# A change to a kernel

A Trainium2 kernel in raw Bass. Each change is traced through the code before it is run; then its result is given, and at the end why.

## The inputs

From the reference program:

~~~python
D_MODEL = 1024
BATCH = 1
SEQ = 256
DEPTH = 2
N_MIXERS = 2
N_ATTN_LAYERS = (DEPTH + 1) // 2
N_GDN_LAYERS = DEPTH // 2
D_FF = 2816
NORM_EPS = 1e-6
ATTN_Q_HEADS = 16
ATTN_KV_HEADS = 4
ATTN_HEAD_DIM = 64
ATTN_GROUP = ATTN_Q_HEADS // ATTN_KV_HEADS
WINDOW = 128
ATTN_BLOCK = 128
ROPE_DIM = ATTN_HEAD_DIM // 4
ROPE_THETA = 500000.0
ATTN_Q_W = ATTN_Q_HEADS * ATTN_HEAD_DIM
ATTN_KV_W = ATTN_KV_HEADS * ATTN_HEAD_DIM
ATTN_IN = ATTN_Q_W + 2 * ATTN_KV_W
GDN_HEADS = 8
GDN_DK = 128
GDN_DV = 128
GDN_CONV = 4
GDN_CHUNK = 64
GDN_QK_W = GDN_HEADS * GDN_DK
GDN_V_W = GDN_HEADS * GDN_DV
GDN_CONV_W = 2 * GDN_QK_W + GDN_V_W
GDN_IN = GDN_CONV_W + GDN_V_W + 2 * GDN_HEADS
kernel_name = "hybrid_swa_sink_gdn_macaron"
_drawn_inputs = setup_inputs
def setup_inputs(seed: int = 0) -> dict:
    key = jax.random.key(seed)
    ks = jax.random.split(key, 24)
    f32 = jnp.float32
    def nrm(k, shape, fan_in):
        return jax.random.normal(k, shape, f32) * (fan_in ** -0.5)
    def gain(k, shape):
        return 1.0 + 0.05 * jax.random.normal(k, shape, f32)
    x = jax.random.normal(ks[0], (BATCH, SEQ, D_MODEL), f32)
    positions = (jnp.arange(SEQ, dtype=jnp.int32)[None, :]
                 + jax.random.randint(ks[1], (BATCH, 1), 0, 4096, dtype=jnp.int32))
    dt = jnp.exp(jax.random.uniform(ks[17], (N_GDN_LAYERS, GDN_HEADS), f32, np.log(1e-3), np.log(1e-1)))
    return {
        "x": x,
        "positions": positions,
        "ffn1_norm": gain(ks[2], (DEPTH, D_MODEL)),
        "ffn1_w_gate_up": nrm(ks[3], (DEPTH, D_MODEL, 2 * D_FF), D_MODEL),
        "ffn1_w_down": nrm(ks[4], (DEPTH, D_FF, D_MODEL), D_FF),
        "mix_norm": gain(ks[5], (DEPTH, D_MODEL)),
        "ffn2_norm": gain(ks[6], (DEPTH, D_MODEL)),
        "ffn2_w_gate_up": nrm(ks[7], (DEPTH, D_MODEL, 2 * D_FF), D_MODEL),
        "ffn2_w_down": nrm(ks[8], (DEPTH, D_FF, D_MODEL), D_FF),
        "attn_w_in": nrm(ks[9], (N_ATTN_LAYERS, D_MODEL, ATTN_IN), D_MODEL),
        "attn_b_in": 0.02 * jax.random.normal(ks[10], (N_ATTN_LAYERS, ATTN_IN), f32),
        "attn_sinks": jax.random.normal(ks[11], (N_ATTN_LAYERS, ATTN_Q_HEADS), f32),
        "attn_w_out": nrm(ks[12], (N_ATTN_LAYERS, ATTN_Q_W, D_MODEL), ATTN_Q_W),
        "attn_b_out": 0.02 * jax.random.normal(ks[13], (N_ATTN_LAYERS, D_MODEL), f32),
        "gdn_w_in": nrm(ks[14], (N_GDN_LAYERS, D_MODEL, GDN_IN), D_MODEL),
        "gdn_conv_w": nrm(ks[15], (N_GDN_LAYERS, GDN_CONV, GDN_CONV_W), GDN_CONV),
        "gdn_A_log": jnp.log(jax.random.uniform(ks[16], (N_GDN_LAYERS, GDN_HEADS), f32, 1.0, 16.0)),
        "gdn_dt_bias": dt + jnp.log(-jnp.expm1(-dt)),
        "gdn_norm_w": gain(ks[18], (N_GDN_LAYERS, GDN_DV)),
        "gdn_w_out": nrm(ks[19], (N_GDN_LAYERS, GDN_V_W, D_MODEL), GDN_V_W),
        "final_norm": gain(ks[20], (D_MODEL,)),
    }
def setup_inputs(seed=0):
    import zlib
    import numpy as np
    out = dict(_drawn_inputs(seed))
    spreads = {}
    factors = {'gdn_norm_w': 2.681}
    for name, (base, spread) in spreads.items():
        noise = np.random.default_rng([zlib.crc32(name.encode()), seed]).standard_normal(out[name].shape)
        drawn = base * np.exp(spread * noise) if base else spread * noise
        out[name] = __import__('jax').numpy.asarray(drawn.astype(out[name].dtype))
    for name, factor in factors.items():
        out[name] = (out[name] * factor).astype(out[name].dtype)
    return out
~~~

## The kernel

This version passes the check below. Parts that the changes do not touch are left out, as marked.

~~~python
from contextlib import ExitStack
import numpy as np
import concourse.bass as bass
from concourse import mybir
ALU = mybir.AluOpType
ACT = mybir.ActivationFunctionType
F32 = mybir.dt.float32
F32R = mybir.dt.float32r
BF16 = mybir.dt.bfloat16
I32 = mybir.dt.int32
AX = mybir.AxisListType.X
P = 128
D = 1024
SEQ = 256
TT = SEQ // P
KT = D // P
DFF = 2816
FC = 256
NCH = DFF // FC
EPS = 1e-6
BANK = 512
# ... lines 22 to 27 stand in the diff
THETA = 500000.0
MASKED = -1e30
# ... lines 30 to 32 left out
CONV = 4
# ... lines 34 to 55 left out
NORM_ROWS, CONV_ROWS = 2 * 3 * KT, CONV * 3 * D // P
def norm_col(e, kt):
    return (e % 3) * 2 * KT + (e // 3) * KT + kt
def quarters(e):
    if e == 6:
        return [(t, half) for t in range(TT) for half in range(2)]
    return [(t, half) for half in range(2) for t in range(TT)]
# ... lines 63 to 112 left out
def build(nc, x, positions, ffn1_norm, ffn1_w_gate_up, ffn1_w_down, mix_norm, ffn2_norm,
# ... lines 114 to 117 left out
    with ctx:
        def sb(name, shape, dt=F32, where=ctx):
            return where.enter_context(nc.sbuf_tensor(name, shape, dt))
        def sem(name):
            return ctx.enter_context(nc.semaphore(name))
# ... lines 123 to 125 left out
        xT_hi, xT_lo = xT[:, :, 0, :], xT[:, :, 1, :]
        w_raw = [sb(f"w_raw{i}", [P, UNIT]) for i in range(RING)]
        w_hi = [sb(f"w_hi{i}", [P, UNIT], F32R) for i in range(RING)]
        w_lo = [sb(f"w_lo{i}", [P, UNIT], F32R) for i in range(RING)]
        y_sb = sb("y_sb", [P, TT, D])
        ident = sb("ident", [P, P])
        rstd_rows = sb("rstd_rows", [P, TT, P])
        norm_cols = sb("norm_cols", [P, NORM_ROWS])
# ... lines 134 to 142 left out
        with ExitStack() as ffn_mem:
            hT_hi = sb("hT_hi", [P, DFF // P * SEQ], F32R, ffn_mem)
            hT_lo = sb("hT_lo", [P, DFF // P * SEQ], F32R, ffn_mem)
            silu_g = [sb(f"silu_g{i}", [P, TT, FC], F32, ffn_mem) for i in range(2)]
# ... lines 147 to 152 stand in the diff
            b_in = sb("b_in", [P, 3 * BANK], F32, att_mem)
            b_out = sb("b_out", [P, D], F32, att_mem)
# ... lines 155 to 180 left out
        with ExitStack() as gdn_mem:
# ... lines 182 to 209 left out
                XT = [sb(f"XT{t}", [P, HG, P], F32, late) for t in range(TT)]
            AT = [y_sb[:, t, D // 2:D].rearrange("p (h n) -> p h n", h=HG) for t in range(TT)]
            X_of = [[X[t], Lm[t]] for t in range(TT)]
        bank = [ctx.enter_context(nc.psum_tensor(f"bank{i}", [P, BANK], F32)) for i in range(8)]
        FIRST_BANKS = [4, 0, 1, 3]
        ENTER_BANKS = {0: (4, 6), 1: (4, 2), 2: (4, 2), 3: (4, 6), 5: (4, 2)}
        FIRST_CHUNK = [(2, 3), (6, 7), (2, 3), (6, 7)]
        CHUNKS = [[(6, 7, 0, 1), (2, 3, 4, 5)], [(0, 1, 2, 3), (4, 5, 6, 7)],
                  [(6, 7, 0, 1), (2, 3, 4, 5)], [(0, 1, 2, 3), (4, 5, 6, 7)]]
        ACC = [(6, 7), (0, 1)]
# ... lines 220 to 222 left out
        def enter_bank(e, n, j):
            t, half = quarters(e)[n]
            if e == E_GDN:
                return bank[((4, 5), (6, 0), (4, 4), (5, 5))[n][j // 2]][:, j * P:(j + 1) * P]
            if e == 0 and n == 0:
                return bank[FIRST_BANKS[j]][:, 0:P]
            return bank[ENTER_BANKS[e][t] + half][:, j * P:(j + 1) * P]
        def chunk_banks(f, j):
# ... lines 231 to 238 stand in the diff
        split_ready = sem("split_ready")
        unit_done = sem("unit_done")
        x_loaded = [[sem(f"x_loaded{t}_{half}") for half in range(2)] for t in range(TT)]
        rows_loaded = sem("rows_loaded")
        conv_loaded = sem("conv_loaded")
        ident_ready = sem("ident_ready")
        cols_psum = sem("cols_psum")
        cols_ready = sem("cols_ready")
        conv_cols_ready = sem("conv_cols_ready")
# ... lines 248 to 255 stand in the diff
        ssq_ready = sem("ssq_ready")
# ... lines 257 to 366 left out
        def wait_split(eng, u0, i=0):
            eng.wait_ge(split_ready, u0 + 1 + 4 * i)
# ... lines 369 to 389 left out
        def raw_wait(u0, i):
            return 32 * (u0 // RING + (0 if u0 % RING < FIRST else 1)) + 32 * i
        @block.sync
        def _(sp):
# ... lines 394 to 399 stand in the diff
            def gate_up(u0, i, w, kh, c):
# ... lines 401 to 403 left out
            def first_part(u0, j):
                v = ffn1_w_gate_up[0].rearrange("(h t p) (g c n) -> h t c p g n", h=2, t=4, p=P, g=2, c=NCH)
                sp.dma_start(w_raw[u0][:, j * BANK:(j + 1) * BANK].rearrange("p (g n) -> p g n", g=2),
                             v[u0 % 2, j, u0 // 2]).then_inc(part_loaded[u0][j], 16)
# ... lines 408 to 428 left out
            def load_x(t, half):
                at = slice(half * BANK, (half + 1) * BANK)
                sp.dma_start(x_sb[:, t, at], x[0, t * P:(t + 1) * P, at]).then_inc(x_loaded[t][half], 16)
            def load_R(g):
                if g:
                    sp.wait_ge(g_fill, FILLS_G * (g - 1) + FILL_O + TT)
                else:
                    sp.wait_ge(cum_stored, 16)
                for t in range(TT):
                    r = cum_dram[t * GH + HG * g:t * GH + HG * (g + 1), :].rearrange("(o h) n -> o (h n)", o=1)
                    sp.dma_start(Lm[t][:].rearrange("p h n -> p (h n)"),
                                 r.broadcast_to([P, HG * P])).then_inc(R_loaded[t], 16)
# ... lines 441 to 448 stand in the diff
            first_part(1, 1)
            load_x(1, 1)
            first_part(1, 2)
            first_part(1, 3)
            for j in range(4):
                first_part(2, j)
# ... lines 455 to 471 left out
            for t in range(TT):
                for half in range(2):
                    at = slice(half * BANK, (half + 1) * BANK)
                    if (t, half) != (1, 0):
                        sp.wait_ge(y_ready[t][half], 1)
                        sp.dma_start(out[0, t * P:(t + 1) * P, at], y_sb[:, t, at]).then_inc(out_stored, 16)
            sp.wait_ge(out_stored, 16 * 2 * TT)
        @block.gpsimd
        def _(pool):
# ... lines 481 to 488 left out
            pool.wait_ge(unit_done, U_ATT)
# ... lines 490 to 526 left out
            pool.wait_ge(unit_done, U_GDN)
# ... lines 528 to 600 left out
        def _(act):
            def split_hi(u0, i=0):
                act.wait_ge(raw_loaded[u0 % RING], raw_wait(u0, i))
                if u0 >= RING:
                    act.wait_ge(unit_done, u0 - RING + 1 + 4 * i)
                act.activation(w_hi[u0 % RING][:], w_raw[u0 % RING][:], ACT.Copy).then_inc(hi_ready, 1)
            def parts_hi(u0):
                for j in range(4):
                    act.wait_ge(part_loaded[u0][j], 16)
# ... lines 610 to 615 stand in the diff
                act.wait_ge(unit_done, u0 - RING + 1)
                at = slice(j * BANK, (j + 1) * BANK)
                act.activation(w_hi[u0 % RING][:, at], w_raw[u0 % RING][:, at], ACT.Copy).then_inc(
                    piece_hi if j < 3 else hi_ready, 1)
            def square(e, t, src, junk):
                act.activation(junk, src, ACT.Square, accum_out=ssq[:, t:t + 1]).then_inc(ssq_ready, 1)
            def root(n, cols=slice(0, TT)):
                act.wait_ge(inv_ready, n)
                act.activation(rstd[:, cols], inv_ms[:, cols], ACT.Sqrt).then_inc(rstd_ready, 1)
            def enter_hi(e, ns=range(4)):
                for n in ns:
                    t, half = quarters(e)[n]
                    act.wait_ge(xT_psum, 4 * e + n + 1)
                    for j in range(4):
                        kt = 4 * half + j
                        z = act.activation(xT_hi[:, kt, t * P:(t + 1) * P], enter_bank(e, n, j), ACT.Copy,
                                           scale=norm_cols[:, norm_col(e, kt):norm_col(e, kt) + 1])
# ... lines 633 to 639 stand in the diff
                for t in range(TT):
                    act.activation(silu_g[0][:, t, :], bank[FIRST_CHUNK[f][t]][:, 0:FC], ACT.Silu,
                                   scale=rstd[:, t:t + 1]).then_inc(silu_ready, 1)
                split_hi(u + 4)
                split_hi(u + 5)
            def first_hT_hi(f):
                act.wait_ge(rows_psum, ROWS_FFN[f])
                act.activation(rstd_rows[:], bank[FIRST_CHUNK[f][0]][:, 0:TT * P].rearrange("p (t n) -> p t n", t=TT),
                               ACT.Copy).then_inc(rows_ready, 1)
                act.wait_ge(hT_psum, f + 1)
                act.activation(hT_hi[:, 0:BANK], bank[4][:], ACT.Copy).then_inc(hT_hi_ready, 1)
            def gate_chunk(f, j, i):
                u, n, banks = U_FFN[f] + 2 * j, (NCH - 1) * f + j, chunk_banks(f, j)
                act.wait_ge(unit_done, u + 2 + 4 * i)
# ... lines 654 to 661 left out
                act.activation(silu_g[j % 2][:], silu_g[j % 2][:], ACT.Silu).then_inc(g_silu, 1)
                split_hi(u + 5, i)
                act.wait_ge(h_cols, n + 2 * i)
                act.activation(hT_hi[:, bass.ds((j + 2 * i) * BANK, BANK)],
                               h_row[j % 2][:].rearrange("p m n -> p (m n)"), ACT.Copy).then_inc(hT_hi_ready, 1)
# ... lines 667 to 673 stand in the diff
                else:
                    enter_hi(e)
                for t in range(TT):
                    square(e, t, x_sb[:, t, :], y_sb[:, t, :])
                split_hi(u + RING - 1)
                if f == 3:
                    act.wait_ge(unit_done, U_FFN[3])
# ... lines 681 to 683 left out
                act.wait_ge(rstd_ready, RSTD_FFN[f])
                first_chunk(f)
# ... lines 686 to 691 stand in the diff
                    gate_chunk(f, 1, i)
                    gate_chunk(f, 2, i)
                rounds(act, two_chunks)
                for d in range(DOWN_UNITS - 1):
                    if u + GU_UNITS + d + RING < U_END:
                        split_hi(u + GU_UNITS + d + RING)
# ... lines 698 to 700 left out
                    if f == 0 and d == 5:
                        act.wait_ge(angle_ready, 1)
                        act.activation(sincos[:].rearrange("p s t h r -> p (s t h r)"),
# ... lines 704 to 724 stand in the diff
            act.dma_start(b_out[:], attn_b_out[0:1, :].broadcast_to([P, D])).then_inc(a_loaded, 16)
# ... lines 726 to 728 left out
            split_hi(U_ATT + RING - 1)
            root(RSTD_ATT)
            act.activation(spare[:], norm_cols[:, 0:1], ACT.Exp)
            def att_evac(f, dst, src):
                act.wait_ge(a_fill, f + 1)
                act.activation(dst, src, ACT.Copy).then_inc(a_evac, 1)
# ... lines 735 to 745 left out
            for s in range(STEPS + 3):
                for n, (c, t) in enumerate(OUTS):
                    if s == HI_STEP[n]:
                        act.wait_ge(oT_psum, n + 1)
                        act.activation(a_oT_hi[:, 4 * c:4 * c + 4, t * P:(t + 1) * P],
                                       bank[2 * c + t][:].rearrange("p (k n) -> p k n", k=4),
                                       ACT.Copy).then_inc(o_hi_ready, 1)
                if s < len(ITEMS):
# ... lines 754 to 759 left out
                    for h in range(2):
                        z = act.activation(pr[:, h, :], scores[:, h, t * P:(t + 1) * P], ACT.Exp,
                                           scale=DH ** -0.5, bias=sm_nmax[:, s, h:h + 1],
# ... lines 763 to 787 left out
            act.wait_ge(unit_done, U_GDN)
# ... lines 789 to 796 left out
            act.activation(rstd_rows[:], bank[7][:, 0:TT * P].rearrange("p (t n) -> p t n", t=TT),
                           ACT.Copy).then_inc(rows_ready, 1)
            act.wait_ge(wba_zero, 1)
            act.wait_ge(g_loaded, 16 * G_LOADS)
            act.activation(wba_hi, wba[:], ACT.Copy).then_inc(wba_hi_ready, 1)
# ... lines 802 to 816 left out
            def split_hi_part(u0, j):
                act.wait_ge(raw_loaded[u0 % RING], raw_wait(u0, 0))
# ... lines 819 to 840 left out
            for g in range(NG):
# ... lines 842 to 844 left out
                def k_scaled():
                    act.wait_ge(k_scales, g + 1)
                    for h in range(HG):
                        z = act.activation(k_dec[:, h, :], bank[4][:, h * DK:(h + 1) * DK], ACT.Copy,
                                           scale=gates[:, 4, 0, HG * g + h:HG * g + h + 1])
                    z.then_inc(g_evac_k, 1)
                    for h in range(HG):
                        z = act.activation(k_w[:, h, :], bank[5][:, h * DK:(h + 1) * DK], ACT.Copy,
                                           scale=sc[:, 6, 1, h:h + 1])
# ... lines 854 to 890 left out
                def z_gate(t):
                    if g:
                        act.wait_ge(O_final, TT * g)
                    act.activation(y_sb[:, t, 0:HG * DK].rearrange("p (h n) -> p h n", h=HG), bank[t][:].rearrange("p (h n) -> p h n", h=HG),
                                   ACT.Silu, scale=rstd[:, t:t + 1]).then_inc(z_silu, 1)
                act.wait_ge(unit_done, U_GDN + 8 * (g + 1))
                z_gate(0)
                for t in range(TT):
                    act.wait_ge(g_fill, FILLS_G * g + FILL_XO + t + 1)
                    act.activation(XT[t][:, 0:2, :], bank[XT_BANK[t]][:, 0:2 * P].rearrange("p (h n) -> p h n", h=2),
                                   ACT.Copy).then_inc(g_evac_act, 1)
# ... lines 902 to 906 left out
                for n in range(1, nl):
                    for t in range(TT):
                        act.wait_ge(XT_psum, TT * ((nl - 1) * g + n - 1) + t + 1)
                        act.activation(XT[t][:, 0:2, :], bank[XT_BANK[t]][:, 0:2 * P].rearrange("p (h n) -> p h n", h=2),
                                       ACT.Copy).then_inc(XT_copied, 1)
                    if n >= 2:
                        split_hi_part(U_GDN + 8 * g + 10, n - 2)
                    if n <= TT:
                        t = n - 1
                        act.wait_ge(g_fill, FILLS_G * g + FILL_V + t + 1)
                        for h in range(HG):
                            z = act.activation(v_beta[:, t, h, :], bank[4 + t][:, h * DK:(h + 1) * DK], ACT.Copy,
                                               scale=sc[:, 4, t, h:h + 1])
# ... lines 920 to 935 left out
                for t in range(TT):
                    act.wait_ge(g_fill, FILLS_G * g + FILL_O + t + 1)
                    act.activation(g_oT_hi[:, HG * g:HG * (g + 1), t * P:(t + 1) * P],
                                   bank[4 + t][:].rearrange("p (h n) -> p h n", h=HG),
                                   ACT.Copy).then_inc(o_hi_ready, 1)
# ... lines 941 to 948 left out
            def final_scale(t, half):
# ... lines 950 to 952 left out
                act.activation(y_sb[:, t, at], y_sb[:, t, at], ACT.Copy,
                               scale=rstd[:, t:t + 1]).then_inc(y_ready[t][half], 1)
# ... lines 955 to 965 left out
        def _(dve):
# ... lines 967 to 971 left out
            def split_lo(u0, i=0):
                dve.wait_ge(hi_ready, u0 + 1 + 4 * i)
                dve.tensor_tensor(w_lo[u0 % RING][:], w_raw[u0 % RING][:], w_hi[u0 % RING][:].bitcast(F32),
                                  ALU.subtract).then_inc(split_ready, 1)
            def parts_lo(u0):
# ... lines 977 to 986 stand in the diff
                at = slice(j * BANK, (j + 1) * BANK)
                if j < 3:
                    dve.wait_ge(piece_hi, 3 * (n - 6) + j + 1)
                else:
                    dve.wait_ge(hi_ready, u0 + 1)
                z = dve.tensor_tensor(w_lo[u0 % RING][:, at], w_raw[u0 % RING][:, at],
                                      w_hi[u0 % RING][:, at].bitcast(F32), ALU.subtract)
                if j == 3:
                    z.then_inc(split_ready, 1)
            def residual(e, n, factor):
# ... lines 997 to 1002 left out
                else:
                    dve.wait_ge(unit_done, RESIDUAL_UNIT[e - 1])
                dve.scalar_tensor_tensor(x_sb[:, t, half * BANK:(half + 1) * BANK], bank[acc[t][half]][:],
                                         factor, x_sb[:, t, half * BANK:(half + 1) * BANK],
                                         ALU.mult, ALU.add).then_inc(resid_ready, 1)
# ... lines 1008 to 1018 stand in the diff
                        xT_hi[:, kt, t * P:(t + 1) * P].bitcast(F32), ALU.mult, ALU.subtract)
# ... lines 1020 to 1026 stand in the diff
                dve.reciprocal(inv_ms[:, cols], mean_sq[:, cols]).then_inc(inv_ready, 1)
            def first_chunk(f):
                u = U_FFN[f]
                for t in range(TT):
                    dve.wait_ge(silu_ready, TT * f + t + 1)
                    dve.scalar_tensor_tensor(h_row[0][:, t, :], bank[FIRST_CHUNK[f][t]][:, FC:2 * FC], 0.5,
                                             silu_g[0][:, t, :], ALU.mult, ALU.mult).then_inc(h_ready, 1)
                split_lo(u + 4)
                split_lo(u + 5)
            def first_hT_lo(f):
                dve.wait_ge(hT_hi_ready, NCH * f + 1)
                dve.tensor_tensor(hT_lo[:, 0:BANK], bank[4][:], hT_hi[:, 0:BANK].bitcast(F32),
                                  ALU.subtract).then_inc(hT_lo_ready, 1)
                dve.wait_ge(rows_ready, ROWS_FFN[f])
            def gate_chunk(f, j, i):
# ... lines 1042 to 1061 left out
                dve.tensor_tensor(hT_lo[:, at], h[:].rearrange("p m n -> p (m n)"), hT_hi[:, at].bitcast(F32),
                                  ALU.subtract).then_inc(hT_lo_ready, 1)
            def enter(e, factor):
                if e == E_GDN:
                    for n in range(2):
                        residual(e, n, factor)
                    enter_lo(e, 0, range(2))
                    enter_lo(e, 0, range(2, 4))
                    enter_lo(e, 1, range(2))
                    residual(e, 2, factor)
                    enter_lo(e, 1, range(2, 4))
                    residual(e, 3, factor)
                    enter_lo(e, 2)
                    enter_lo(e, 3)
                    split_lo(PHASE_UNIT[e] + 2)
                elif e:
                    for n in range(3):
                        residual(e, n, factor)
                    enter_lo(e, 0)
                    enter_lo(e, 1)
                    residual(e, 3, factor)
                    enter_lo(e, 2)
# ... lines 1084 to 1090 stand in the diff
                    parts_lo(2)
                inverse_rms(TT * (e + 1))
            def ffn(f, factor):
                u = U_FFN[f]
                enter(E_FFN[f], factor)
                split_lo(u + RING - 1)
# ... lines 1097 to 1109 left out
            def angles():
# ... lines 1111 to 1122 left out
                after(dve.tensor_scalar(turns[:], turns[:], ROUND, None, ALU.subtract))
                for part in TURN:
                    after(dve.scalar_tensor_tensor(ang[:], turns[:], -part, ang[:], ALU.mult, ALU.add))
# ... lines 1126 to 1147 stand in the diff
            dve.wait_ge(a_loaded, 16 * A_LOADS)
            dve.tensor_scalar(nsink[:], sink[:], -1.0, None, ALU.mult)
            split_lo(U_ATT + 4)
            dve.wait_ge(unit_done, U_ATT + 2)
# ... lines 1152 to 1176 left out
            def q_bias(c, tiles=range(TT)):
                if c and tiles == (0,):
                    dve.wait_ge(q_tile, 1)
                else:
                    dve.wait_ge(unit_done, U_ATT + 4 + 2 * c)
# ... lines 1182 to 1190 left out
            for s in range(STEPS + 4):
# ... lines 1192 to 1226 left out
                if BIAS_STEP <= s < BIAS_STEP + 4:
                    t, half = (s - BIAS_STEP) // 2, (s - BIAS_STEP) % 2
                    at = slice(half * BANK, (half + 1) * BANK)
                    dve.wait_ge(xT_psum, 4 * E_ATT + 4)
# ... lines 1231 to 1301 left out
            for g in range(NG):
# ... lines 1303 to 1382 left out
                for n, b in enumerate(LEVELS):
# ... lines 1384 to 1395 left out
                    for t in range(TT):
                        dve.wait_ge(Z_psum, TT * (nl * g + n) + t + 1)
                        dve.tensor_tensor(next_halves(X_of[t][y], b, 0), by_next(half_of(X_of[t][x], 0), b),
                                          by_next(bank[Z_BANK[t]][:, 0:2 * P], b), ALU.subtract).then_inc(X_ready, 1)
# ... lines 1400 to 1464 left out
        def _(pe):
            def products(out_ap, a, b, start, stop, **kw):
                pe.matmul(out_ap, a[0], b[0], start=start, stop=False, **kw)
                pe.matmul(out_ap, a[0], b[1], start=False, stop=False, **kw)
                return pe.matmul(out_ap, a[1], b[0], start=False, stop=stop, **kw)
            def x_of(kt, t):
                at = slice(t * P, (t + 1) * P)
                return xT_hi[:, kt, at], xT_lo[:, kt, at]
            def ring(u0, at):
                return w_hi[u0 % RING][:, at], w_lo[u0 % RING][:, at]
            def enter(e, n):
                t, half = quarters(e)[n]
                if e == 0:
                    pe.wait_ge(x_loaded[t][half], 16)
                else:
                    pe.wait_ge(resid_ready, 4 * (e - 1) + n + 1)
# ... lines 1481 to 1510 stand in the diff
                    pe.wait_ge(h_cols, n - 2 + 2 * i)
                elif j == 2:
                    pe.wait_ge(hT_lo_ready, NCH * f + 1)
                for kh in range(2):
                    u0 = u + kh
                    by_parts = u0 < FIRST and not looped(i)
                    if not by_parts:
# ... lines 1518 to 1524 stand in the diff
                        for m in range(4):
                            w = ring(u0, slice(q * BANK + m * P, q * BANK + (m + 1) * P))
                            pe.matmul(banks[m][:], w[0], xT[:, kt, :, :].rearrange("p s n -> p (s n)"),
                                      start=(kt == 0), stop=False, skip_group_check=True)
                            z = pe.matmul(banks[m][:, 0:SEQ], w[1], xT_hi[:, kt, :], start=False,
                                          stop=(kt == KT - 1), skip_group_check=True)
                    z.then_inc(unit_done, 1)
# ... lines 1532 to 1545 left out
            def out_unit(u0, d, n, operand, ready, e, acc=ACC, halfway=None, skip=False):
                wait_split(pe, u0 + d)
                for m, (t, half) in enumerate(quarters(e)):
# ... lines 1549 to 1558 left out
                    if m == 3:
                        z.then_inc(unit_done, 1)
                    elif d == n - 1:
                        z.then_inc(acc_done, 1)
                        if m == 2 and e != 6:
                            enter(e, 1)
            def hT(kt, t):
# ... lines 1566 to 1577 stand in the diff
                rounds(pe, two_chunks)
                pe.wait_ge(h_cols, (NCH - 1) * (f + 1) - 1)
                for d in range(DOWN_UNITS):
                    out_unit(U_FFN[f] + GU_UNITS, d, DOWN_UNITS, hT,
                             lambda kt, t: pe.wait_ge(hT_lo_ready, NCH * f + kt // 2 + 1), e_next, ACC_OF[e_next])
            def warm(count):
# ... lines 1584 to 1594 stand in the diff
                    pe.wait_ge(a_evac, f - 1)
                return bank[4 + f % 2]
            def a_fill4(f, sources):
                b = a_bank(f)
                for n, s in enumerate(sources):
                    z = pe.transpose(b[:, n * P:(n + 1) * P], s, ident[:])
                z.then_inc(a_fill, 1)
            def q_part(ms):
                for m in ms:
# ... lines 1604 to 1611 left out
                    elif m > 7 and j == 3:
                        z.then_inc(unit_done, 1)
# ... lines 1614 to 1649 left out
            for s in range(STEPS):
# ... lines 1651 to 1673 left out
                for n, items in enumerate(FILLS):
                    t, p = ITEMS[items[0]]
                    if PV_STEP[n] == s:
# ... lines 1677 to 1679 left out
                        else:
                            pe.wait_ge(band_split, BAND_FILLS.index(n) + 1)
# ... lines 1682 to 1694 left out
            for d in range(2):
                for j in range(2):
                    z = out_part(1, 0, d, j)
                z.then_inc(unit_done, 1)
# ... lines 1699 to 1721 left out
            def channel_unit(u0, kh, banks, e=None, part=range(4 * HG)):
                wait_split(pe, u0)
                if e is not None:
                    pe.wait_ge(xT_lo_ready, 4 * e + quarters(e).index((TT - 1, kh)) + 1)
                for m in part:
# ... lines 1727 to 1733 left out
                    if m == 4 * HG - 1:
                        z.then_inc(unit_done, 1)
            def rstd_in_rows():
                pe.wait_ge(rstd_ready, RSTD_GDN)
                for t in range(TT):
                    z = pe.matmul(bank[7][:, t * P:(t + 1) * P], rstd[:, t:t + 1].broadcast_to([P, P]), ident[:],
                                  start=True, stop=True)
                z.then_inc(rows_psum, 1)
            def entered_channel_unit(u0, kh, banks):
                wait_split(pe, u0)
                for j in range(4):
                    kt = 4 * kh + j
# ... lines 1746 to 1752 stand in the diff
                        z = products(bank[banks[h // 2]][:, (h % 2) * SEQ:(h % 2 + 1) * SEQ],
                                     ring(u0, slice(j * BANK + h * P, j * BANK + (h + 1) * P)),
                                     (xT_hi[:, kt, :], xT_lo[:, kt, :]),
                                     start=(kt == 0 and h % 2 == 0), stop=(kt == KT - 1), skip_group_check=True)
                    if j == 3:
                        z.then_inc(unit_done, 1)
                    elif kh == 0 and j < 2:
                        enter(E_GDN, 2 + j)
            def by_quarters(u0, banks, part):
                for m in part:
# ... lines 1763 to 1767 left out
                    if m == 4 * HG - 1:
                        z.then_inc(unit_done, 1)
# ... lines 1770 to 1964 left out
~~~

## The check

Each version is built for the chip and then run in the instruction-level simulator with its race detector on. The run must end, and the outputs must be finite and agree with the reference within bounds. A version can fail by a data race, a semaphore race, a deadlock, NaN or inf, wrong values, a read of memory that it has not written, or a refusal by the build. The simulator fills memory that was never written with NaN and refuses most reads of bytes that still belong to an earlier tile.

## Change 1, to the kernel above

~~~diff
--- before.py
+++ after.py
@@ -22,6 +22,7 @@
 UNIT = 2048
 RING = 4
 FIRST = 3
+ENTRIES = 9
 HQ, HKV, DH = 16, 4, 64
 PAIRS = HQ // 2
 ROT = 8
@@ -147,6 +148,7 @@
             h_row = [sb(f"h_row{i}", [P, TT, FC], F32, ffn_mem) for i in range(2)]
             final_w = sb("final_w", [P, D], F32, ffn_mem)
             norm_rows, conv_rows = h_row[1][0:NORM_ROWS, 0, 0:P], h_row[1][0:CONV_ROWS, 1, 0:P]
+            x_first = silu_g[0][:].rearrange("p t n -> p (t n)").rearrange("p (k n) -> p k n", k=4)
         with ExitStack() as att_mem:
             a_oT_hi = sb("a_oT_hi", [P, KT, SEQ], F32R, att_mem)
             a_oT_lo = sb("a_oT_lo", [P, KT, SEQ], F32R, att_mem)
@@ -231,8 +233,10 @@
             return [bank[b] for b in CHUNKS[f][0 if j % 2 else 1]]
         raw_loaded = [sem(f"raw_loaded{i}") for i in range(RING)]
         part_loaded = [[sem(f"part_loaded{u}_{j}") for j in range(4)] for u in range(FIRST)]
-        first_hi = sem("first_hi")
-        first_split = sem("first_split")
+        x_turned = sem("x_turned")
+        x_scaled = sem("x_scaled")
+        entry_hi = sem("entry_hi")
+        entry_lo = sem("entry_lo")
         part_hi = sem("part_hi")
         part_split = sem("part_split")
         hi_ready = sem("hi_ready")
@@ -248,8 +252,6 @@
         resid_ready = sem("resid_ready")
         rows_psum = sem("rows_psum")
         rows_ready = sem("rows_ready")
-        early_hi = sem("early_hi")
-        early_lo = sem("early_lo")
         xT_psum = sem("xT_psum")
         xT_hi_ready = sem("xT_hi_ready")
         xT_lo_ready = sem("xT_lo_ready")
@@ -394,6 +396,8 @@
             def load(u0, i, src):
                 if u0 >= RING or looped(i):
                     wait_split(sp, u0 - RING, i)
+                if u0 == RING:
+                    sp.wait_ge(unit_done, 1)
                 for half in range(2):
                     dst, s = src(half)
                     sp.dma_start(dst(w_raw[u0 % RING]), s).then_inc(raw_loaded[u0 % RING], 16)
@@ -441,8 +445,8 @@
             load_x(0, 0)
             first_part(0, 0)
             first_part(0, 1)
+            first_part(0, 2)
             load_x(1, 0)
-            first_part(0, 2)
             first_part(0, 3)
             load_x(0, 1)
             first_part(1, 0)
@@ -610,6 +614,12 @@
                     at = slice(j * BANK, (j + 1) * BANK)
                     act.activation(w_hi[u0][:, at], w_raw[u0][:, at], ACT.Copy).then_inc(
                         part_hi if j < 3 else hi_ready, 1)
+            def first_weights_hi(js):
+                for j in js:
+                    act.wait_ge(part_loaded[0][j], 16)
+                    at = slice(j * BANK, (j + 1) * BANK)
+                    act.activation(w_hi[0][:, at], w_raw[0][:, at], ACT.Copy).then_inc(
+                        part_hi if j < 3 else hi_ready, 1)
             def piece_hi_part(n, j):
                 u0 = U_ATT + n
                 act.wait_ge(raw_loaded[u0 % RING], raw_wait(u0, 0))
@@ -633,7 +643,9 @@
                         if j == 3:
                             z.then_inc(xT_hi_ready, 1)
                         elif e == E_GDN and n < 2 and j == 1:
-                            z.then_inc(early_hi, 1)
+                            z.then_inc(entry_hi, 1)
+                        elif e == 0:
+                            z.then_inc(entry_hi, 1)
             def first_chunk(f):
                 u = U_FFN[f]
                 act.wait_ge(unit_done, u + 2)
@@ -667,7 +679,10 @@
             def ffn(f):
                 e, u = E_FFN[f], U_FFN[f]
                 if f == 0:
-                    enter_hi(e, range(1, 3))
+                    first_weights_hi(range(3))
+                    enter_hi(e, range(1, 2))
+                    first_weights_hi(range(3, 4))
+                    enter_hi(e, range(2, 3))
                     parts_hi(1)
                     enter_hi(e, range(3, 4))
                     parts_hi(2)
@@ -686,6 +701,9 @@
                 if f == 0:
                     act.wait_ge(cols_psum, 2)
                     act.activation(conv_cols[:], bank[5][:, 0:CONV_ROWS], ACT.Copy).then_inc(conv_cols_ready, 1)
+                    act.activation(norm_cols[:, 2 * KT:NORM_ROWS],
+                                   bank[5][:, CONV_ROWS + 2 * KT:CONV_ROWS + NORM_ROWS],
+                                   ACT.Copy).then_inc(cols_ready, 1)
                 def two_chunks(i):
                     if not looped(i):
                         first_hT_hi(f)
@@ -704,21 +722,23 @@
                                        ang[:].rearrange("p s t a -> p (s t a)"), ACT.Sin).then_inc(rope_ready, 1)
             for n, w in enumerate([ffn1_norm, mix_norm, ffn2_norm]):
                 act.dma_start(norm_rows[n * 2 * KT:(n + 1) * 2 * KT, :],
-                              w.rearrange("l (t p) -> (l t) p", p=P)).then_inc(rows_loaded, 16)
+                              w.rearrange("l (t p) -> (l t) p", p=P)).then_inc(conv_loaded if n else rows_loaded, 16)
             act.dma_start(conv_rows,
                           gdn_conv_w[0].rearrange("j (t p) -> (j t) p", p=P)).then_inc(conv_loaded, 16)
             act.wait_ge(cols_psum, 1)
-            act.activation(norm_cols[:], bank[7][:, 0:NORM_ROWS], ACT.Copy).then_inc(cols_ready, 1)
+            act.activation(norm_cols[:, 0:2 * KT], bank[7][:, 0:2 * KT], ACT.Copy).then_inc(cols_ready, 1)
             act.wait_ge(cols_ready, 1)
-            act.wait_ge(xT_psum, 1)
             for j in range(4):
-                act.activation(xT_hi[:, j, 0:P], bank[FIRST_BANKS[j]][:, 0:P], ACT.Copy,
-                               scale=norm_cols[:, norm_col(0, j):norm_col(0, j) + 1]).then_inc(
-                                   first_hi if j < 3 else xT_hi_ready, 1)
-                act.wait_ge(part_loaded[0][j], 16)
-                at = slice(j * BANK, (j + 1) * BANK)
-                act.activation(w_hi[0][:, at], w_raw[0][:, at], ACT.Copy).then_inc(first_hi if j < 3 else hi_ready, 1)
+                if j < 3:
+                    act.wait_ge(x_turned, j + 1)
+                else:
+                    act.wait_ge(xT_psum, 1)
+                act.activation(x_first[:, j, :], bank[FIRST_BANKS[j]][:, 0:P], ACT.Copy,
+                               scale=norm_cols[:, norm_col(0, j):norm_col(0, j) + 1]).then_inc(x_scaled, 1)
+            act.wait_ge(x_scaled, 4)
+            act.activation(xT_hi[:, 0:4, 0:P], x_first, ACT.Copy).then_inc(xT_hi_ready, 1)
             ffn(0)
+            act.wait_ge(cols_ready, 2)
             enter_hi(E_ATT)
             act.wait_ge(unit_done, U_ATT)
             act.dma_start(b_in[:], attn_b_in[0:1, :].broadcast_to([P, 3 * BANK])).then_inc(a_loaded, 16)
@@ -977,10 +997,19 @@
                 for j in range(4):
                     at = slice(j * BANK, (j + 1) * BANK)
                     if j < 3:
-                        dve.wait_ge(part_hi, 3 * (u0 - 1) + j + 1)
+                        dve.wait_ge(part_hi, 3 * u0 + j + 1)
                     else:
                         dve.wait_ge(hi_ready, u0 + 1)
                     dve.tensor_tensor(w_lo[u0][:, at], w_raw[u0][:, at], w_hi[u0][:, at].bitcast(F32),
+                                      ALU.subtract).then_inc(part_split if j < 3 else split_ready, 1)
+            def first_weights_lo(js):
+                for j in js:
+                    at = slice(j * BANK, (j + 1) * BANK)
+                    if j < 3:
+                        dve.wait_ge(part_hi, j + 1)
+                    else:
+                        dve.wait_ge(hi_ready, 1)
+                    dve.tensor_tensor(w_lo[0][:, at], w_raw[0][:, at], w_hi[0][:, at].bitcast(F32),
                                       ALU.subtract).then_inc(part_split if j < 3 else split_ready, 1)
             def piece_lo_part(n, j):
                 u0 = U_ATT + n
@@ -1008,11 +1037,15 @@
             def enter_lo(e, n, js=range(4)):
                 t, half = quarters(e)[n]
                 if e == E_GDN and js[-1] < 2:
-                    dve.wait_ge(early_hi, n + 1)
-                else:
+                    dve.wait_ge(entry_hi, ENTRIES + n + 1)
+                elif e:
                     dve.wait_ge(xT_hi_ready, 4 * e + n + 1)
                 for j in js:
                     kt = 4 * half + j
+                    if e == 0 and j < 3:
+                        dve.wait_ge(entry_hi, 3 * (n - 1) + j + 1)
+                    elif e == 0:
+                        dve.wait_ge(xT_hi_ready, n + 1)
                     z = dve.scalar_tensor_tensor(
                         xT_lo[:, kt, t * P:(t + 1) * P], enter_bank(e, n, j),
                         norm_cols[:, norm_col(e, kt):norm_col(e, kt) + 1],
@@ -1020,7 +1053,9 @@
                     if j == 3:
                         z.then_inc(xT_lo_ready, 1)
                     elif e == E_GDN and n % 2:
-                        z.then_inc(early_lo, 1)
+                        z.then_inc(entry_lo, 1)
+                    elif e == 0:
+                        z.then_inc(entry_lo, 1)
             def inverse_rms(count, cols=slice(0, TT)):
                 dve.wait_ge(ssq_ready, count)
                 after(dve.tensor_scalar(mean_sq[:, cols], ssq[:, cols], 1.0 / D, EPS, ALU.mult, ALU.add))
@@ -1084,7 +1119,9 @@
                     enter_lo(e, 3)
                     split_lo(PHASE_UNIT[e] + 2)
                 else:
+                    first_weights_lo(range(3))
                     enter_lo(e, 1)
+                    first_weights_lo(range(3, 4))
                     enter_lo(e, 2)
                     parts_lo(1)
                     enter_lo(e, 3)
@@ -1126,22 +1163,9 @@
                 after(dve.tensor_scalar(ang[:, 1], ang[:, 1], TWO_PI / 4, None, ALU.add))
                 dve.tensor_scalar(ang[:], ang[:], PI_BELOW, -PI_BELOW, ALU.min, ALU.max).then_inc(angle_ready, 1)
             dve.wait_ge(cols_ready, 1)
-            for j in range(4):
-                at = slice(j * BANK, (j + 1) * BANK)
-                if j < 3:
-                    dve.wait_ge(first_hi, 2 * j + 1)
-                else:
-                    dve.wait_ge(xT_hi_ready, 1)
-                z = dve.scalar_tensor_tensor(xT_lo[:, j, 0:P], bank[FIRST_BANKS[j]][:, 0:P],
-                                             norm_cols[:, norm_col(0, j):norm_col(0, j) + 1],
-                                             xT_hi[:, j, 0:P].bitcast(F32), ALU.mult, ALU.subtract)
-                if j < 3:
-                    dve.wait_ge(first_hi, 2 * j + 2)
-                else:
-                    z.then_inc(xT_lo_ready, 1)
-                    dve.wait_ge(hi_ready, 1)
-                dve.tensor_tensor(w_lo[0][:, at], w_raw[0][:, at], w_hi[0][:, at].bitcast(F32),
-                                  ALU.subtract).then_inc(first_split if j < 3 else split_ready, 1)
+            dve.wait_ge(xT_hi_ready, 1)
+            dve.tensor_tensor(xT_lo[:, 0:4, 0:P], x_first, xT_hi[:, 0:4, 0:P].bitcast(F32),
+                              ALU.subtract).then_inc(xT_lo_ready, 1)
             ffn(0, None)
             enter(E_ATT, 0.5)
             split_lo(U_ATT + RING - 1)
@@ -1481,30 +1505,55 @@
                 for j in range(4):
                     kt = 4 * half + j
                     z = pe.transpose(enter_bank(e, n, j), x_sb[:, t, kt * P:(kt + 1) * P], ident[:])
+                    if (e, n) == (0, 0) and j < 3:
+                        z.then_inc(x_turned, 1)
                 z.then_inc(xT_psum, 1)
             def in_unit(u0, i, kh, banks, e=None):
                 by_parts = u0 < FIRST and not looped(i)
                 if not by_parts:
                     wait_split(pe, u0, i)
                 for t in range(TT):
-                    if e is not None and (e or kh or t):
+                    if e:
                         pe.wait_ge(xT_lo_ready, 4 * e + quarters(e).index((t, kh)) + 1)
                     for j in range(4):
+                        if e == 0 and j < 3:
+                            pe.wait_ge(entry_lo, 3 * (quarters(e).index((t, kh)) - 1) + j + 1)
+                        elif e == 0:
+                            pe.wait_ge(xT_lo_ready, quarters(e).index((t, kh)) + 1)
                         if by_parts and t == 0:
-                            if j < 3 and u0 == 0:
-                                pe.wait_ge(first_split, j + 1)
-                            elif j < 3:
-                                pe.wait_ge(part_split, 3 * (u0 - 1) + j + 1)
+                            if j < 3:
+                                pe.wait_ge(part_split, 3 * u0 + j + 1)
                             else:
                                 wait_split(pe, u0)
                         z = products(bank[banks[t]][:], x_of(4 * kh + j, t), ring(u0, slice(j * BANK, (j + 1) * BANK)),
                                      start=(kh == 0 and j == 0), stop=(kh == 1 and j == 3))
-                        if e == 0 and kh == 0 and t == 0 and j != 1:
-                            enter(e, max(j, 1))
+                        if e == 0 and t == 0 and j == 0:
+                            enter(e, 3)
                     if t == TT - 1:
                         z.then_inc(unit_done, 1)
                     if e and kh == 0:
                         enter(e, 2 + t)
+            def first_unit():
+                first, second = FIRST_CHUNK[0]
+                for j in range(4):
+                    pe.wait_ge(x_scaled, j + 1)
+                    pe.wait_ge(part_loaded[0][j], 16)
+                    pe.matmul(bank[first][:], x_first[:, j, :], w_raw[0][:, j * BANK:(j + 1) * BANK],
+                                  start=(j == 0), stop=False)
+                    if j == 2:
+                        enter(0, 1)
+                for j in range(4):
+                    if j < 3:
+                        pe.wait_ge(entry_lo, j + 1)
+                        pe.wait_ge(part_split, j + 1)
+                    else:
+                        pe.wait_ge(xT_lo_ready, 2)
+                        wait_split(pe, 0)
+                    z = products(bank[second][:], x_of(j, 1), ring(0, slice(j * BANK, (j + 1) * BANK)),
+                                 start=(j == 0), stop=False)
+                    if j == 1:
+                        enter(0, 2)
+                z.then_inc(unit_done, 1)
             def gate_chunk(f, j, i):
                 u, n, banks = U_FFN[f] + 2 * j, (NCH - 1) * f + j, chunk_banks(f, j)
                 if looped(i):
@@ -1518,7 +1567,7 @@
                         wait_split(pe, u0, i)
                     for q in range(4):
                         if by_parts and q < 3:
-                            pe.wait_ge(part_split, 3 * (u0 - 1) + q + 1)
+                            pe.wait_ge(part_split, 3 * u0 + q + 1)
                         elif by_parts:
                             wait_split(pe, u0)
                         kt = 4 * kh + q
@@ -1566,12 +1615,15 @@
                 at = slice(kt * SEQ + t * P, kt * SEQ + (t + 1) * P)
                 return hT_hi[:, at], hT_lo[:, at]
             def ffn(f, e_next):
-                for kh in range(2):
+                if f == 0:
+                    first_unit()
+                for kh in range(1 if f == 0 else 0, 2):
                     in_unit(U_FFN[f] + kh, 0, kh, FIRST_CHUNK[f], E_FFN[f])
                 if f == 0:
-                    pe.wait_ge(conv_loaded, 16)
-                    pe.transpose(bank[5][:, 0:CONV_ROWS], conv_rows,
-                                 ident[0:CONV_ROWS, 0:CONV_ROWS]).then_inc(cols_psum, 1)
+                    pe.wait_ge(conv_loaded, 16 * 3)
+                    pe.transpose(bank[5][:, 0:CONV_ROWS], conv_rows, ident[0:CONV_ROWS, 0:CONV_ROWS])
+                    pe.transpose(bank[5][:, CONV_ROWS:CONV_ROWS + NORM_ROWS], norm_rows,
+                                 ident[0:NORM_ROWS, 0:NORM_ROWS]).then_inc(cols_psum, 1)
                 def two_chunks(i):
                     gate_chunk(f, 1, i)
                     gate_chunk(f, 2, i)
@@ -1584,11 +1636,12 @@
                 for n in range(count):
                     pe.transpose(bank[5][:, 0:P], ident[:], ident[:])
             pe.wait_ge(ident_ready, 1)
-            warm(14)
-            pe.wait_ge(rows_loaded, 16 * 3)
-            pe.transpose(bank[7][:, 0:NORM_ROWS], norm_rows, ident[0:NORM_ROWS, 0:NORM_ROWS]).then_inc(cols_psum, 1)
+            warm(7)
+            pe.wait_ge(rows_loaded, 16)
+            pe.transpose(bank[7][:, 0:2 * KT], norm_rows[0:2 * KT, :],
+                         ident[0:2 * KT, 0:2 * KT]).then_inc(cols_psum, 1)
             enter(0, 0)
-            warm(6)
+            warm(2)
             ffn(0, E_ATT)
             def a_bank(f):
                 if f >= 2:
@@ -1746,7 +1799,7 @@
                     if kh and j == 3:
                         rstd_in_rows()
                     if j < 3:
-                        pe.wait_ge(early_lo, 3 * kh + j + 1)
+                        pe.wait_ge(entry_lo, ENTRIES + 3 * kh + j + 1)
                     else:
                         pe.wait_ge(xT_lo_ready, 4 * E_GDN + 2 * kh + 2)
                     for h in range(HG):
~~~

### Trace

1. The diff, hunk by hunk.
- `ENTRIES = 9`; `x_first` is a [128,4,128] F32 view of `silu_g[0]`.
- Semaphores: `x_turned`, `x_scaled`, `entry_hi`, `entry_lo` are new; `first_hi`, `first_split`, `early_hi`, `early_lo` are removed.
- SP: `load` waits `unit_done >= 1` for u0 = 4; `first_part(0, 2)` moves ahead of `load_x(1, 0)`.
- ACT: `first_weights_hi`; `entry_hi` increments for e = 0; a late copy of `norm_cols[:, 16:48]` from bank 5; two norm DMAs move to `conv_loaded`; the opening writes `x_first`, then `xT_hi[:, 0:4, 0:P]`.
- DVE: `part_hi` counts shift by 3; `first_weights_lo`; per-j waits in `enter_lo`; one opening subtract.
- PE: `x_turned`; `first_unit` (fp32 matmul on `w_raw[0]`, banks 2, 3); second transpose into bank 5; `warm(7)`, `warm(2)`; bank 7 transpose cut to 16 rows.

2. Banks for e = 0. `quarters(0)` = (0,0), (1,0), (0,1), (1,1). n=0 uses banks 4, 0, 1, 3. With `ENTER_BANKS[0] = (4, 6)`: n=1 is bank 6, n=2 is bank 5, n=3 is bank 7. For n = 1 to 3, all four j share one bank, as columns `j * P:(j + 1) * P`.

3. Counts.
- `entry_hi`: n = 1, 2, 3 with j = 0..2 give 9, equal to `ENTRIES`. The GDN waits are 10 and 11.
- `entry_lo`: 9 likewise; GDN waits run from 10.
- `in_unit` with kh=1: t=0 has index 2, so waits 4..6; t=1 has index 3, so waits 7..9.
- `part_hi` and `part_split`: unit 0 gives 1..3, unit 1 gives 4..6, unit 2 gives 7..9, matching `3 * u0 + j + 1`.
- `xT_hi_ready`: opening gives 1, n=1 gives 2, matching `n + 1`.
- `conv_loaded`: 3 DMAs give 48, and the wait is 48. `rows_loaded`: one DMA, wait 16.
All agree.

4. Opening, bank by bank. PE writes bank 4 (`x_turned` 1), bank 0, bank 1, then bank 3 (`xT_psum` 1). ACT reads each after its own wait while PE writes a different bank. `x_first` is written by ACT; PE waits `x_scaled >= j+1`; ACT waits `x_scaled >= 4` before re-reading; DVE waits `xT_hi_ready >= 1`. Every column is written before its first read.

5. PE overwrites in `first_unit`. Bank 3 is written with `start=(j == 0)` after `x_scaled >= 4`, and DVE no longer reads the FIRST_BANKS. `enter(0, 1)` writes bank 6, which is fresh. `enter(0, 3)` writes bank 7, last read by the `cols_ready` copy; that precedes `x_scaled` through `act.wait_ge(cols_ready, 1)`. Closed by those waits.

6. Does `silu_g[0]` get overwritten under a reader of `x_first`? `first_chunk` waits `unit_done >= u + 2`. Unit 1's matmuls wait `xT_lo_ready >= 3`, a count that includes the opening subtract. All three readers, PE, DVE and ACT's own copy, are finished.

7. `w_raw[0]` is now read by PE. The refill at u0 = 4 waits `unit_done >= 1`, which is attached to the last matmul of `first_unit`. The Trainium skill, "TensorE: Matmul & The Clock Gate", states that matmuls complete in program order. The added wait covers it.

8. Per-j hand-over on bank 6 (n=1). ACT:
`act.wait_ge(xT_psum, 4 * e + n + 1)`, then four activations reading `enter_bank(0, 1, j)`, bank 6 columns 0:128, 128:256, 256:384, 384:512, with no wait between them. After j=0: `z.then_inc(entry_hi, 1)`.
DVE, j=0: `dve.wait_ge(entry_hi, 3 * (n - 1) + j + 1)` is a wait for 1, then `scalar_tensor_tensor` reads `enter_bank(0, 1, 0)`, bank 6 columns 0:128, all 128 partitions.
Is that DVE read ordered against ACT's reads j=1, 2, 3 of bank 6? ACT waits on nothing from DVE, and DVE has waited only for j=0. The earlier DVE waits are `cols_ready >= 1`, `xT_hi_ready >= 1` and `part_hi` up to 3; all come from ACT instructions issued before `enter_hi(e, range(1, 2))`. So DVE can start its bank 6 read while ACT does j=1, 2 or 3.
The Trainium skill, "PSUM — Partial Sum Buffer", states that two engines on one bank and quadrant at once collide, ScalarE read against VectorE read included, even on disjoint columns, and that guards go by bank.
In the version before, `dve.wait_ge(xT_hi_ready, 4 * e + n + 1)` stood ahead of the loop and fired only after ACT's j=3, so the engines never shared the bank. The change turns that into `elif e:` and removes it for e = 0.

9. Does the passing GDN early path show that such sharing is tolerated? There `enter_bank` picks `((4, 5), (6, 0), ...)[n][j // 2]`: j = 0, 1 and j = 2, 3 sit in different banks exactly for n < 2, where the early signal is used. DVE reads bank 4 while ACT moves to bank 5. For n = 2, 3, one bank each, the full wait is kept. The old opening also used four separate banks. The code always split banks for early hand-over; the e = 0 path does not. The overlap of step 8 stands, and repeats on bank 5 (n=2) and bank 7 (n=3).

10. Remaining places.
- Bank 5 at `enter(0, 2)` follows only PE's own warm transposes. The later transposes (96 + 48 = 144 columns) follow unit 1, which waited `xT_lo_ready >= 3`, the end of DVE's n=2 reads.
- The late `norm_cols[:, 16:48]` copy reads columns 112:144, written by the second transpose. ACT waits `cols_ready >= 2` before `enter_hi(E_ATT)`; DVE follows through `xT_hi_ready`. For e = 0, `norm_col` is 0..7, inside the early copy.
- The next writer of bank 5 is `gate_chunk` with j=2, banks (2,3,4,5). The late copy carries `cols_ready`, which PE does not visibly wait on; the waits in lines left out decide it.
- Deadlock: ACT does weights 0..2, then waits `xT_psum >= 2`; PE issues `enter(0, 1)` at j=2 before its `entry_lo` waits. `enter(0, 2)` at j=1 needs only `entry_lo >= 2`; `hi_ready >= 1` comes before ACT's n=2 wait. `enter(0, 3)` comes after `part_split >= 4`, produced before DVE's `enter_lo(e, 3)`. No cycle.
- The bank 2 group opens with F32 operands on both sides and continues with F32R products without `start`. Each matmul has matching dtypes and 512 output columns; the Trainium skill does not say that mixing in a group is refused.

11. Weighing. Counts, values and progress hold. The first fault met is on bank 6: DVE's read at `entry_hi >= 1` has no ordering with ACT's reads j=1..3 of the same bank, which is unordered on every schedule. The bank 5 question comes later and is undecided. A pass needs the detector to ignore read-against-read on disjoint columns of one bank. The forecast is a PSUM bank conflict reported as a data race.

Verdict before the run: it fails with a data race (chance of passing: 24 in 100).

### Result

The version failed with a data race.

~~~text
PsumBankConflict: PSUM bank conflict (core 0): DVE READ(bank6) and the earlier Activation READ(bank6) both use PSUM bank 6, partitions 0-31, and nothing orders them: the earlier instruction is Activation instruction #17 and engine DVE is only synchronized with Activation instructions through #14.
Prior Instruction I-918 : ACT Activation out=[dt.float32r@xT_set+1664:[[4096, 128], [1, 128]]] in=[dt.float32@bank6_set+384:[[512, 128], [1, 128]], 0, dt.float32@norm_cols_set+3:[[48, 128], [1, 1]], 0] func=ActivationFunctionType.Copy  update:S[xT_hi_ready]++1
Current Instruction I-2266 : DVE TensorScalarPtr wait:S[entry_hi]>=1 out=[dt.float32r@xT_set+384:[[4096, 128], [1, 128]]] in=[dt.float32@bank6_set:[[512, 128], [1, 128]], dt.float32@norm_cols_set:[[48, 128], [1, 1]], dt.float32@xT_set+128:[[4096, 128], [1, 128]]] op0=AluOpType.mult reverse0=False op1=AluOpType.subtract reverse1=False apply_transpose=False is_tensor_scalar_addr=False is_scalar_tensor_tensor=True is_tensor_tensor_scan=False negate_second_output=False  update:S[entry_lo]++1
~~~

## Trying a fix

Step 8 found it: DVE's I-2266, released by `entry_hi` >= 1, reads bank 6 columns 0:128, while Activation's I-918, the j=3 copy from column 384, is unordered with it. DVE is synchronized through Activation #14 only; the read is #17. Banks 5 and 7 need the same full wait.

~~~diff
--- before.py
+++ after.py
@@ -1039,5 +1039,5 @@
                 if e == E_GDN and js[-1] < 2:
                     dve.wait_ge(entry_hi, ENTRIES + n + 1)
-                elif e:
+                else:
                     dve.wait_ge(xT_hi_ready, 4 * e + n + 1)
                 for j in js:
~~~

For e = 0 DVE now waits `xT_hi_ready` >= n + 1, which ACT's j=3 copy raises, so banks 6, 5 and 7 each pass whole from ACT to DVE. PE keeps its per-j `entry_lo` waits, and no count changes. Each `enter(0, n)` precedes the PE waits that need it, so no cycle appears. The bank 5 norm copy precedes `hT_hi_ready`, which leads to PE's `hT_lo_ready` wait. The mixed F32 and F32R group remains the main risk. Chance of passing: 82 in 100.

The patched version passed the check.

The run confirms that the full wait on `xT_hi_ready` ends the conflict and that nothing else in the check fails, the mixed F32 and F32R group included; the patched version was not run on a chip. The patch cures the fault. It gives up the per-j hand-over from ACT to DVE, so the `entry_hi` waits for e = 0 no longer hold anything back; PE keeps its per-j `entry_lo` waits. Banks 5 and 7 were not tested alone.

## Why change 1 failed

The rule that decides comes from the Trainium skill, "PSUM — Partial Sum Buffer": two engines on one bank and quadrant at once collide, read against read and on disjoint columns too. In the passing kernel these reads were protected by `dve.wait_ge(xT_hi_ready, 4 * e + n + 1)` ahead of the loop. On a chip an overlap raises `PSUM_COLLISION` and colliding readers mostly get wrong data (not run).

The trace in hindsight. The forecast before the run was right. Step 8 decided it, and the message settles step 11's doubt about read against read on disjoint columns. The repeat on banks 5 and 7 that step 9 names was reported by no run; the patched version closes it with the same wait.

Step 10 is false in "`enter(0, 2)` at j=1 needs only `entry_lo >= 2`": it also follows `part_split >= 2` and waits `x_loaded[0][1] >= 16`; no cycle results.

Step 10 is also false in leaving the late bank 5 copy against `gate_chunk` to lines left out, and step 11 in calling it undecided. With j=2 outside the loop, PE waits `pe.wait_ge(hT_lo_ready, NCH * f + 1)`, which is printed. `first_hT_lo` raises that count after its wait for `hT_hi_ready`, and ACT raises `hT_hi_ready` only in copies that it issues after the late copy. No run reported that pair.

To carry over. When a wait for a whole PSUM tile is replaced by per-block signals between two of TensorE, ScalarE and VectorE, map each block to its bank and its 32-partition quadrants. Check that some wait orders every access of the one engine, read or write, against every access of the other to the same bank and quadrant; disjoint columns do not separate the two.
